# A change to a kernel

A Trainium2 kernel in raw Bass. Each change is traced through the code before it is run; then its result is given, and at the end why.

## The inputs

From the reference program:

~~~python
D_MODEL = 2048
BATCH = 1
SEQ = 256
DEPTH = 1
D_POOL = D_MODEL // 2
POOL_WINDOWS = (2, 4, 8, 16)
POOL_GROUPS = len(POOL_WINDOWS)
POOL_GW = D_POOL // POOL_GROUPS
D_HGRN = D_MODEL // 2
HGRN_HEAD_DIM = 128
HGRN_HEADS = D_HGRN // HGRN_HEAD_DIM
CHUNK = 64
D_IN = D_POOL + 4 * D_HGRN + 2 * D_MODEL
D_FF = ((8 * D_MODEL // 3 + 127) // 128) * 128
CONV_WIDTH = 3
PLE_DIM = 256
EPS = 1e-6
kernel_name = "hybrid_pool_hgrn2_gated_block"
_drawn_inputs = setup_inputs
def setup_inputs(seed: int = 0) -> dict:
    key = jax.random.key(seed)
    ks = jax.random.split(key, 24)
    f32 = jnp.float32
    def nrm(k, shape, scale):
        return jax.random.normal(k, shape, f32) * scale
    L = DEPTH
    return {
        "x": nrm(ks[0], (BATCH, SEQ, D_MODEL), 1.0),
        "p": nrm(ks[1], (DEPTH, BATCH, SEQ, PLE_DIM), 1.0),
        "ln_mix_w": 1.0 + nrm(ks[2], (L, D_MODEL), 0.02),
        "w_in": nrm(ks[3], (L, D_MODEL, D_IN), D_MODEL ** -0.5),
        "pool_mix_w": nrm(ks[4], (L, POOL_GROUPS, POOL_GW, POOL_GW), POOL_GW ** -0.5),
        "pool_scale": 1.0 + nrm(ks[5], (L, D_POOL), 0.02),
        "hgrn_lb_logits": nrm(ks[6], (DEPTH + 1, D_HGRN), 0.1),
        "hgrn_norm_w": 1.0 + nrm(ks[7], (L, D_HGRN), 0.02),
        "w_branch_a": nrm(ks[8], (L, D_POOL, D_MODEL), D_POOL ** -0.5),
        "w_branch_b": nrm(ks[9], (L, D_HGRN, D_MODEL), D_HGRN ** -0.5),
        "w_out": nrm(ks[10], (L, D_MODEL, D_MODEL), D_MODEL ** -0.5),
        "ln_ffn_w": 1.0 + nrm(ks[11], (L, D_MODEL), 0.02),
        "w_up": nrm(ks[12], (L, D_MODEL, 2 * D_FF), D_MODEL ** -0.5),
        "conv_w": nrm(ks[13], (L, CONV_WIDTH, 2 * D_FF), CONV_WIDTH ** -0.5),
        "conv_b": nrm(ks[14], (L, 2 * D_FF), 0.01),
        "w_down": nrm(ks[15], (L, D_FF, D_MODEL), D_FF ** -0.5),
        "ln_ple_w": 1.0 + nrm(ks[16], (L, D_MODEL), 0.02),
        "w_ple_gate": nrm(ks[17], (L, D_MODEL, D_MODEL), D_MODEL ** -0.5),
        "w_ple": nrm(ks[18], (L, PLE_DIM, D_MODEL), PLE_DIM ** -0.5),
        "ln_final_w": 1.0 + nrm(ks[19], (D_MODEL,), 0.02),
    }
def setup_inputs(seed=0):
    import zlib
    import numpy as np
    out = dict(_drawn_inputs(seed))
    spreads = {}
    factors = {'ln_mix_w': 3.473,
     'pool_scale': 59.1,
     'hgrn_norm_w': 78.232,
     'ln_ffn_w': 14.316,
     'conv_b': 27.988,
     'ln_ple_w': 200.0,
     'ln_final_w': 24.504,
     'w_ple_gate': 22.832,
     'p': 8.0,
     'w_ple': 8.0}
    for name, (base, spread) in spreads.items():
        noise = np.random.default_rng([zlib.crc32(name.encode()), seed]).standard_normal(out[name].shape)
        drawn = base * np.exp(spread * noise) if base else spread * noise
        out[name] = __import__('jax').numpy.asarray(drawn.astype(out[name].dtype))
    for name, factor in factors.items():
        out[name] = (out[name] * factor).astype(out[name].dtype)
    return out
~~~

## The kernel

This version passes the check below. Parts that the changes do not touch are left out, as marked.

~~~python
from contextlib import ExitStack
import concourse.bass as bass
import numpy as np
from concourse import mybir
ALU = mybir.AluOpType
ACT = mybir.ActivationFunctionType
AX_X = mybir.AxisListType.X
F32 = mybir.dt.float32
F32R = mybir.dt.float32r
I32 = mybir.dt.int32
P = 128
SEQ = 256
TB = SEQ // P
D = 2048
KD = D // P
D_POOL = 1024
D_HGRN = 1024
WINDOWS = (2, 4, 8, 16)
GW = D_POOL // len(WINDOWS)
HEADS = 8
CHUNK = 64
D_IN = D_POOL + 4 * D_HGRN + 2 * D
D_FF = ((8 * D // 3 + 127) // 128) * 128
KF = D_FF // P
PLE = 256
EPS = 1e-6
NCOL = 512
NQ = D // NCOL
FW = NCOL // 2
LAST_FW = D_FF % FW
HALVES = (64, 32, 16, 8, 4, 2, 1)
LN_MIN = 2.0 ** -64
RING = 4
LEAD = RING - 1
UK = KD // 2
UB = D_POOL // P // 2
UD = (KF + 1) // 2
NUP = (D_FF + FW - 1) // FW
MIX = 10 * UK
WOUT = MIX + NQ * 2 * (UK + UB)
UP = WOUT + NQ * UK
DOWN = UP + NUP * UK
GATE = DOWN + NQ * UD
UNITS = GATE + NQ * (UK + 1)
C_MIX = 10
C_WOUT = C_MIX + 4 * NQ
C_UP = C_WOUT + NQ
C_DOWN = C_UP + NUP
C_GATE = C_DOWN + NQ
COL_Q, COL_F, COL_I, COL_G = (D_POOL + j * D_HGRN for j in range(4))
COL_GA = D_POOL + 4 * D_HGRN
COL_GB = COL_GA + D
PROJ = [c + NCOL * g for g in range(2) for c in (COL_Q, COL_F, COL_I, COL_G)] + [0, NCOL]
END = [UK * (c + 1) for c in range(10)]
LEVEL0 = [END[4 * g + 1] + 5 + 2 * g for g in range(2)]
PV = [LEVEL0[g] + 26 for g in range(2)]
OBT = [PV[g] + 4 + 2 * g for g in range(2)]
def level_slot(g, l):
    return LEVEL0[g] + 3 * (l - 1)
def merge_slot(n, k):
    return MIX + n * 2 * (UK + UB) + (2 * UK - 1 if n and k == 0 else UK, 2 * UK, 2 * UK + UB, 2 * (UK + UB))[k]
def gate_unit(n, i, a=0):
    return MIX + n * 2 * (UK + UB) + 2 * i + a
OUT_ORDER = ([(i, a) for a in range(2) for i in range(2)] + [(i, a) for i in range(2, UK - 2) for a in range(2)]
             + [(i, a) for a in range(2) for i in range(UK - 2, UK)])
def out_unit(p, i, a=0):
    return WOUT + 2 * UK * p + OUT_ORDER.index((i, a))
def out_slot(n):
    return WOUT + 2 * UK * (n // 2) + 2 * UK - 2 + 2 * (n % 2)
X1_LAG = (2, 2, 1, 2)
def up_slot(j):
    return UP + UK * (j + 1)
def down_slot(n):
# ... lines 74 to 80 stand in the diff
N_OUTS = sum(map(len, OUT_AT))
SEVENS = ([gate_unit(n, i) for n in range(1, NQ) for i in GATES_AT] + [out_unit(p, i) for p in range(2) for i in OUT_AT[p]]
          + [down_unit(p, i) for p in range(2) for i in SEVEN_AT[p]])
SEVEN = {u: q for q, u in enumerate(SEVENS)}
OUT_FORMS = [2, 4, 3]
DOWN_FORMS = len(GATES_AT) + len(OUT_FORMS)
FORM = ([f for n in range(1, NQ) for f in range(len(GATES_AT))] + [len(GATES_AT) + OUT_FORMS.index(i) for p in range(2) for i in OUT_AT[p]]
        + [DOWN_FORMS + q for q in range(len(SEVENS) - N_GATES - N_OUTS)])
N_FORMS = FORM[-1] + 1
SUMS_AT = {MIX + 2 * UK - 5 + 3 * f: f for f in range(len(GATES_AT))}
SUMS_AT.update((WOUT + at, len(GATES_AT) + f) for f, at in enumerate([-12, -9, 12]))
SUMS_AT.update((max(u - 4, DOWN + UK), FORM[q]) for u, q in SEVEN.items() if u >= DOWN)
FIRST_FORM_AT = min(s for s in SUMS_AT if s >= DOWN)
# ... lines 94 to 100 stand in the diff
    return GATE + (UK + 1) * n + UK
def ple_slot(n):
    return gate_slot(n) + 1
def chunk_end(c):
    if c < C_MIX:
        return END[c]
    if c < C_WOUT:
        return merge_slot((c - C_MIX) // 4, (c - C_MIX) % 4)
    if c < C_UP:
        return out_slot(c - C_WOUT)
    if c < C_DOWN:
        return up_slot(c - C_UP)
    if c < C_GATE:
        return down_slot(c - C_DOWN)
    return (gate_slot, ple_slot)[(c - C_GATE) % 2]((c - C_GATE) // 2)
P_T = GATE + 4
X_TOK_AT = [gate_unit(NQ - 1, UK) + 2 * n + 4 for n in range(NQ)]
MIX_LAG = 7
PAD = max(WINDOWS)
SQ_AT = 6
MS_AT = SQ_AT + 4
STORE0 = MS_AT + 3
AUX_USES = sorted(
    [(MS_AT, "ms"), (STORE0 + 1, "qT0"), (END[4] + 2, "qT1")]
    + [(END[4 * g + 1] + 1, f"fT{g}") for g in range(2)]
    + [(LEVEL0[g] + 1, f"diag{g}") for g in range(2)]
    + [(level_slot(g, l) + 3, f"prod{g}.{l}") for g in range(2) for l in range(1, 9)]
    + [(PV[g], f"pv{g}") for g in range(2)]
    + [(OBT[g], f"obT{g}") for g in range(2)]
    + [(END[8 + g] + 1 + MIX_LAG * k, f"{('uT', 'mix')[k]}{g}") for g in range(2) for k in range(2)]
    + [(out_slot(n) + X1_LAG[n], f"x1T{n}") for n in range(NQ)]
    + [(UP + 5, "rB")]
)
AUX = {name: a for a, (_, name) in enumerate(AUX_USES)}
AUX_AT = {}
for _slot, _name in AUX_USES:
    AUX_AT.setdefault(_slot, []).append(_name)
assert len(AUX) == len(AUX_USES)
VECS = [("ln_mix", KD), ("ln_ffn", KD), ("ln_ple", KD), ("pool_scale", 8), ("hgrn_norm", 8), ("lb", 16)]
VCOL = {}
_n = 0
for _name, _rows in VECS:
    VCOL[_name] = _n
    _n += _rows
NVEC = _n
UP_PAIRS = (NUP - 2) // 2
X2_AT = {down_slot(n) + 2: n for n in range(NQ)}
MT_AT = {merge_slot(n, 3) + 2: n for n in range(NQ)}
GATES_COMBINE_AT = [gate_unit(n, GATES_AT[-1]) + 5 for n in range(NQ)]
OUT_COMBINE_AT = [out_unit(p, OUT_AT[p][-1]) + 5 for p in range(2)]
COMBINE_AT = [down_slot(2 * p) - 4 for p in range(2)]
SPLIT_TB = 3
def up_tile(j):
    return max(2 * j - 1, 0)
FILL = 312
def plus(base, per, it):
    return base if it is None else it * per + base
def build(nc, x, x_t, p_t, vecs, convs, w_in, pool_mix_w, w_branch_a, w_branch_b, w_out, w_up, w_down,
          w_ple_gate, w_ple, ln_final_w, ident_c, levels_c, counts_c, out):
    with ExitStack() as ctx:
        def sem(name):
            return ctx.enter_context(nc.semaphore(name))
        def sb(name, shape, dt=F32, where=ctx):
            return where.enter_context(nc.sbuf_tensor(name, shape, dt))
        ident = sb("ident", [P, P])
        vecT = sb("vecT", [P, NVEC])
        convT = sb("convT", [P, 4, 2 * KF])
        lbT = sb("lbT", [P, 2, HEADS])
        ssq = sb("ssq", [P, 4, TB, NQ])
# ... lines 170 to 183 left out
        xT = sb("xT", [P, KD, 2, SEQ], F32R)
        xT_hi, xT_lo = xT[:, :, 0, :], xT[:, :, 1, :]
        raw = sb("raw", [P, RING, 2, NCOL])
        w_hi = sb("w_hi", [P, RING, 2, NCOL], F32R)
        w_lo = sb("w_lo", [P, RING, 2, NCOL], F32R)
        early = ExitStack()
        x_all = sb("x_all", [P, KD + KD * SEQ], F32, early)
        ln_mix, x_raw = x_all[:, 0:KD], x_all[:, KD:].rearrange("p (k t) -> p k t", t=SEQ)
        early.close()
        mixer = ExitStack()
        yaT_hi = sb("yaT_hi", [P, 8, SEQ], F32R, mixer)
        yaT_lo = sb("yaT_lo", [P, 8, SEQ], F32R, mixer)
        obT_hi = sb("obT_hi", [P, 8, SEQ], F32R, mixer)
        obT_lo = sb("obT_lo", [P, 8, SEQ], F32R, mixer)
        pooling = ExitStack()
        wT = sb("wT", [P, 4, PAD + SEQ], F32, pooling)
        pooling.close()
        sig_a = sb("sig_a", [P, TB, NCOL], F32, mixer)
        sig_b = sb("sig_b", [P, TB, NCOL], F32, mixer)
        hg = ExitStack()
        tok = sb("tok", [P, TB, NCOL], F32, hg)
        qT = sb("qT", [P, 4, SEQ], F32, hg)
        kT = sb("kT", [P, 4, SEQ], F32, hg)
        bT = sb("bT", [P, 4, SEQ], F32, hg)
        dec = sb("dec", [P, 2, 4 * SEQ], F32, hg)
        scT = sb("scT", [P, 8, P], F32, hg)
        scX = sb("scX", [P, 4, P], F32, hg)
        v_tok = sb("v_tok", [P, TB, NCOL], F32, hg)
        g_tok = sb("g_tok", [P, TB, NCOL], F32, hg)
        scan_keep = sb("scan_keep", [P, P], F32, hg)
        levels = sb("levels", [P, len(HALVES), 2, P // 2], F32, hg)
        dT = sb("dT", [P, 4, SEQ], F32, hg)
        counts = sb("counts", [P, 4, PAD], F32, hg)
        uT = sb("uT", [P, 2, 4, PAD + SEQ], F32, hg)
        mixw = sb("mixw", [P, 4, 2, GW], F32, hg)
        hg.close()
        mg = ExitStack()
        mT_hi = sb("mT_hi", [P, KD, SEQ], F32R, mg)
        mT_lo = sb("mT_lo", [P, KD, SEQ], F32R, mg)
        m_tok = sb("m_tok", [P, TB, NCOL], F32, mg)
        mg.close()
        mixer.close()
        ffn = ExitStack()
        aT_hi = sb("aT_hi", [P, KF, SEQ], F32R, ffn)
        aT_lo = sb("aT_lo", [P, KF, SEQ], F32R, ffn)
        up_tmp = ExitStack()
        z = sb("z", [P, 4, SEQ], F32, up_tmp)
        cv = sb("cv", [P, 4, SEQ], F32, up_tmp)
        act_sig = sb("act_sig", [P, 2, SEQ], F32, up_tmp)
        act = sb("act", [P, 2, SEQ], F32, up_tmp)
        rB = sb("rB", [P, SEQ], F32, up_tmp)
        up_tmp.close()
        w_sums = sb("w_sums", [P, 4, NCOL], F32, ffn)
        a_sums = sb("a_sums", [P, 2, SEQ], F32, ffn)
        a_sums_hi = sb("a_sums_hi", [P, 2, 4, P], F32R, ffn)
        a_sums_lo = sb("a_sums_lo", [P, 2, 4, P], F32R, ffn)
        ffn.close()
        w_sums_hi, w_sums_lo = (xT[:, KD // 2 + 4 * k:KD // 2 + 4 * (k + 1), :, :].rearrange("p k h t -> p (k h t)")
                                .rearrange("p (a n) -> p a n", n=NCOL) for k in range(2))
        last = ExitStack()
        lnf = sb("lnf", [P, D], F32, last)
        sig_g = sb("sig_g", [P, TB, NCOL], F32, last)
        p_raw = sb("p_raw", [P, 2, SEQ], F32, last)
        pT_hi = sb("pT_hi", [P, 2, SEQ], F32R, last)
        pT_lo = sb("pT_lo", [P, 2, SEQ], F32R, last)
        last.close()
        main = ctx.enter_context(nc.psum_tensor("main", [P, 2, TB, NCOL], F32))
        aux = ctx.enter_context(nc.psum_tensor("aux", [P, 2, 2 * NCOL], F32))
# ... lines 252 to 258 stand in the diff
        raw_half = [sem(f"raw_half{r}") for r in range(RING)]
        junk_set, first_hi, hi_half, lo_half = map(sem, ("junk_set", "first_hi", "hi_half", "lo_half"))
        sq_part, sum_part = sem("sq_part"), sem("sum_part")
        const_in, vec_in, conv_in, tok_in, late_in, p_in, lnf_in, out_done = map(
            sem, ("const_in", "vec_in", "conv_in", "tok_in", "late_in", "p_in", "lnf_in", "out_done"))
        lb_ready, scan_keep_set, half_set = map(sem, ("lb_ready", "scan_keep_set", "half_set"))
        xT_hi_ready, xT_ready = map(sem, ("xT_hi_ready", "xT_ready"))
        tok_ready = sem("tok_ready")
        qT_ready, sig_f, gate_lin, gate_f, log_f, b_ready = map(
            sem, ("qT_ready", "sig_f", "gate_lin", "gate_f", "log_f", "b_ready"))
        arg_ready, dec_ready, qk_ready = map(sem, ("arg_ready", "dec_ready", "qk_ready"))
        arg_part = sem("arg_part")
        sc_zero, sc_ready, scX_ready = map(sem, ("sc_zero", "sc_ready", "scX_ready"))
        v_ready, g_sig, g_ready = map(sem, ("v_ready", "g_sig", "g_ready"))
        o_ready, o_sq, o_sum, o_ms, o_root, o_rstd, o_gated, o_normed = map(
            sem, ("o_ready", "o_sq", "o_sum", "o_ms", "o_root", "o_rstd", "o_gated", "o_normed"))
        obT_hi_ready, obT_ready = map(sem, ("obT_hi_ready", "obT_ready"))
        pad_set, uT_ready, sums_ready, means_ready, dT_ready, yaT_hi_ready, yaT_ready = map(
            sem, ("pad_set", "uT_ready", "sums_ready", "means_ready", "dT_ready", "yaT_hi_ready", "yaT_ready"))
        gates_ready, gated, m_ready, mT_hi_ready, mT_ready = map(
            sem, ("gates_ready", "gated", "m_ready", "mT_hi_ready", "mT_ready"))
        x_new, sq_ready, ms_sum, ms_ready, root_ready, rstd_ready = map(
            sem, ("x_new", "sq_ready", "ms_sum", "ms_ready", "root_ready", "rstd_ready"))
        z_half, z_read, z_ready, conv0, conv1, conv2, sig_u, prod_u, act_ready, aT_hi_ready, aT_ready = map(
            sem, ("z_half", "z_read", "z_ready", "conv0", "conv1", "conv2", "sig_u", "prod_u", "act_ready", "aT_hi_ready", "aT_ready"))
        pT_hi_ready, pT_ready, sig_ready, emb_ready, y_pre = map(
            sem, ("pT_hi_ready", "pT_ready", "sig_ready", "emb_ready", "y_pre"))
        w_diffs, w_summed, w_sums_hi_ready, w_sums_ready, w_sums_done = map(
            sem, ("w_diffs", "w_summed", "w_sums_hi_ready", "w_sums_ready", "w_sums_done"))
        a_joined, a_sum_part, a_summed, a_sums_hi_ready, a_sums_ready = map(
            sem, ("a_joined", "a_sum_part", "a_summed", "a_sums_hi_ready", "a_sums_ready"))
        x2_turned, copied, combined = map(sem, ("x2_turned", "copied", "combined"))
        m_turned, gate_sums = sem("m_turned"), sem("gate_sums")
        gate_done, ple_done, end_sq, base_sum, base_ready, end_ms, end_root, end_rstd = map(
            sem, ("gate_done", "ple_done", "end_sq", "base_sum", "base_ready", "end_ms", "end_root", "end_rstd"))
        y_low, y_high = sem("y_low"), sem("y_high")
        newton = sem("newton")
        def row_tiles(w):
            return w[0].rearrange("(k p) n -> p k n", p=P)
        w_in_v, w_a_v, w_b_v, w_out_v = map(row_tiles, (w_in, w_branch_a, w_branch_b, w_out))
        w_up_v, w_down_v, w_pg_v, w_ple_v = map(row_tiles, (w_up, w_down, w_ple_gate, w_ple))
        def aux_flat(name):
            return aux[:, AUX[name] % 2, :]
        def aux_blocks(name, n=4):
            return aux[:, AUX[name] % 2, 0:n * SEQ].rearrange("p (b t) -> p b t", t=SEQ)
        def aux_arrived(eng, name, it=None):
# ... lines 305 to 311 stand in the diff
            eng.wait_ge(units_done, plus(chunk_end(c), 2 * UK, it))
        def main_acc(c, tb, width=NCOL):
            if C_MIX <= c < C_WOUT and (c - C_MIX) % 4 >= 2:
                return aux[:, 1 - (c - C_MIX) % 2, tb * NCOL:tb * NCOL + width]
            return main[:, c % 2, tb, 0:width]
        def gate_product(k):
            return aux[:, 1 - k % 2, (k // 2) * NCOL:(k // 2 + 1) * NCOL]
        def m_blocks():
            return aux[:, 0, :].rearrange("p (b t) -> p b t", t=SEQ)
        def sums_parts(q):
            if q < N_GATES:
                return gate_sums_hi, gate_sums_lo
            return w_sums_hi, w_sums_lo
        def form_place(f):
            return 2 if f == 2 else f % 2
        def form_parts(f):
            if f == 2:
                return [t[:, KD - 4:KD - 2, :].rearrange("p k (h t) -> p (k h) t", t=P) for t in (mT_hi, mT_lo)]
            return a_sums_hi[:, f % 2], a_sums_lo[:, f % 2]
        def form_before(f):
            return max(e for e in range(f) if form_place(e) == form_place(f))
        def down_acc(n, tb):
            return main[:, n, tb, :] if n < 2 else aux[:, n - 2, tb * NCOL:(tb + 1) * NCOL]
        def product(p, k):
            return main[:, k // 2, k % 2, :] if p else aux[:, k // 2, (k % 2) * NCOL:(k % 2 + 1) * NCOL]
        def x2_blocks(n):
            flat = main[:, n, :, :].rearrange("p b n -> p (b n)") if n < 2 else aux[:, n - 2, :]
            return flat.rearrange("p (b t) -> p b t", t=SEQ)
        def last_ple(b):
            return main[:, (C_GATE + 1) % 2, 1 - b, 0:FW]
        def up_acc(j, b=slice(0, 4)):
            banks = aux[:].rearrange("p a (b n) -> p (a b) n", n=NCOL) if j % 2 else main[:].rearrange("p a b n -> p (a b) n")
            return banks[:, b, :]
        def width_of(u, it):
            return 2 * LAST_FW if it is None and UP <= u < UP + UK else NCOL
        def cols(n):
            return slice(n * NCOL, (n + 1) * NCOL)
        def in_time(tb):
            return slice(2 * P - 1, P - 1, -1) if tb else slice(0, P)
        def groups(ap, m):
            return ap.rearrange("p h (n a m) -> p h n a m", a=2, m=m)
        def keys_and_queries(l):
            e = dec[:, l % 2, :].rearrange("p (k h t) -> p k h t", k=2, h=4)
            return [groups(e[:, k], HALVES[l - 1]) for k in range(2)]
        def first_and_second(t, l):
            return [groups(t[:, :, tb * P:(tb + 1) * P], HALVES[l - 1]) for tb in range(TB)]
        def halves(ap, m):
            return ap.rearrange("p (n a m) -> p n a m", a=2, m=m)
        bT_flat = bT[:].rearrange("p h t -> p (h t)")
        kT_flat = kT[:].rearrange("p h t -> p (h t)")
        qT_flat = qT[:].rearrange("p h t -> p (h t)")
        o_heads = dec[:, 0, :].rearrange("p (b n) -> p b n", b=TB)
        block = ctx.enter_context(nc.Block())
        @block.sync
        def _(sp):
            def slot_split(u, it=None):
                if u >= RING:
                    lo_arrived(sp, u - RING, it)
                if u - RING in SEVEN and it is None:
                    sp.wait_ge(w_summed, 2 * (SEVEN[u - RING] + 1))
            def rows(u, w, k, col):
                slot_split(u)
                n = min(2, w.shape[1] - k)
                sp.dma_start(raw[:, u % RING, 0:n, :], w[:, k:k + n, col:col + NCOL]).then_inc(raw_full[u % RING], 32)
            def up_unit(u, k, col, width, it=None):
                def src(c):
                    at = slice(c, c + width) if it is None else bass.ds(it * (2 * FW) + c, width)
                    return w_up_v[:, k:k + 2, at]
                slot_split(u, it)
                sp.dma_start(raw[:, u % RING, :, 0:width], src(col)).then_inc(raw_full[u % RING], 16)
                sp.dma_start(raw[:, u % RING, :, width:2 * width], src(D_FF + col)).then_inc(raw_full[u % RING], 16)
# ... lines 383 to 386 left out
            def x_tok_piece(u):
                if u in X_TOK_AT:
                    n = X_TOK_AT.index(u)
                    sp.wait_ge(w_sums_done, 2 * N_GATES)
                    sp.dma_start(x_tok[:, :, cols(n)], x_v[:, :, cols(n)]).then_inc(tok_in, 16)
            def half_rows(u):
                slot_split(u)
                at = slice(PROJ[0], PROJ[0] + NCOL)
                if u:
                    sp.dma_start(raw[:, u % RING, 0, :], w_in_v[:, 2 * u, at]).then_inc(raw_half[u % RING], 16)
                sp.dma_start(raw[:, u % RING, 1, :], w_in_v[:, 2 * u + 1, at]).then_inc(raw_full[u % RING], 32)
# ... lines 398 to 402 left out
            for u in range(UK, MIX):
                rows(u, w_in_v, 2 * (u % UK), PROJ[u // UK])
# ... lines 405 to 411 left out
            for n in range(NQ):
                if n:
                    for i in range(UK):
                        for col in (COL_GA, COL_GB):
                            rows(u, w_in_v, 2 * i, col + n * NCOL)
                            u += 1
                for w, k, col in ((w_in_v, UK, COL_GA), (w_in_v, UK, COL_GB), (w_a_v, UB, 0), (w_b_v, UB, 0))[2 if n else 0:]:
                    for i in range(k):
                        rows(u, w, 2 * i, col + n * NCOL)
                        x_tok_piece(u)
                        u += 1
            for p in range(2):
                for i, a in OUT_ORDER:
                    rows(u, w_out_v, 2 * i, (2 * p + a) * NCOL)
# ... lines 426 to 436 left out
            for p in range(2):
                for i in range(UD):
                    for a in range(2):
                        rows(u, w_down_v, 2 * i, (2 * p + a) * NCOL)
                        u += 1
            for n in range(NQ):
                for i in range(UK):
                    rows(u, w_pg_v, 2 * i, n * NCOL)
# ... lines 445 to 449 left out
                rows(u, w_ple_v, 0, n * NCOL)
# ... lines 451 to 468 left out
        def _(pe):
# ... lines 470 to 515 left out
            def row_tile(u, c, i, n, hi, lo, k, a, tb, width=NCOL, tiles=2):
# ... lines 517 to 519 left out
                wh = w_hi[:, u % RING, a, 0:width]
                wl = w_lo[:, u % RING, a, 0:width]
# ... lines 522 to 531 left out
            def first_row_tile():
                wh, wl = w_hi[:, 0, 0, :], w_lo[:, 0, 0, :]
# ... lines 534 to 576 left out
            def ring_tile(u, t):
                return w_hi[:, u % RING, t, :], w_lo[:, u % RING, t, :]
# ... lines 579 to 589 left out
            def down_seven(u, p, i, a):
                q = SEVEN[u - a]
                first, end = i == SEVEN_AT[p][0], i == SEVEN_AT[p][-1]
# ... lines 593 to 605 left out
            def down_sums(u, p, i, half):
                q = SEVEN[u]
                first, end = i == SEVEN_AT[p][0], i == SEVEN_AT[p][-1]
# ... lines 609 to 688 left out
            def up_rows(j, u, i, it=None, blocks=4):
# ... lines 690 to 694 left out
                def long_rows():
                    for a in range(2):
                        k = 2 * i + a
                        for b in range(blocks):
                            mm = pe.matmul(up_acc(j, b), w_hi[:, u % RING, a, b * P:(b + 1) * P],
                                           xT[:, k, :, :].rearrange("p h t -> p (h t)"), start=(k == 0), stop=(k == KD - 1))
                    return mm
                def short_rows():
                    for a in range(2):
                        k = 2 * i + a
                        for b in range(blocks):
                            mm = pe.matmul(up_acc(j, b)[:, 0:SEQ], w_lo[:, u % RING, a, b * P:(b + 1) * P], xT[:, k, 0, :],
# ... lines 707 to 831 left out
            for n in range(NQ):
# ... lines 833 to 855 left out
                for k, (hi, lo) in enumerate(((yaT_hi, yaT_lo), (obT_hi, obT_lo))):
# ... lines 857 to 892 left out
            for p in range(2):
# ... lines 894 to 897 left out
                for i in range(UD):
                    if p == 0:
                        pe.wait_ge(aT_ready, min(i + 2, NUP))
                    for a in range(2):
                        if i in SEVEN_AT[p]:
# ... lines 903 to 923 left out
            for tb in range(TB):
# ... lines 925 to 938 left out
                for b in range(2):
# ... lines 940 to 942 left out
                    for a in range(2):
                        wh, wl = (w[:, (u + SPLIT_TB) % RING, a, b * FW:(b + 1) * FW] for w in (w_hi, w_lo))
# ... lines 945 to 950 left out
        def _(ac):
            def split_hi(u, it=None):
                if u >= UNITS:
                    return
                ac.wait_ge(raw_full[u % RING], plus(32 * (u // RING + 1), 32 * (2 * UK // RING), it))
                if u >= RING:
                    ac.wait_ge(units_done, plus(u - RING + 1, 2 * UK, it))
                w = width_of(u, it)
                if it is None and u - 1 in SEVEN:
                    ac.activation(w_hi[:, u % RING, 1, :], raw[:, u % RING, 1, :], ACT.Copy).then_inc(hi_full, 1)
                    return
                ac.activation(w_hi[:, u % RING, :, 0:w], raw[:, u % RING, :, 0:w], ACT.Copy).then_inc(hi_full, 1)
                if it is None and u in LO_BY_DMA:
                    ac.activation(w_lo[:, u % RING, :, :], raw[:, u % RING, :, :], ACT.Copy, scale=-1.0).then_inc(hi_negated, 1)
# ... lines 965 to 983 left out
            def half_hi(u):
                ac.wait_ge(raw_half[u % RING], 16 * (u // RING + 1))
                if u >= RING:
                    ac.wait_ge(units_done, u - RING + 1)
                ac.activation(w_hi[:, u % RING, 0, :], raw[:, u % RING, 0, :], ACT.Copy).then_inc(hi_half, 1)
                ac.wait_ge(raw_full[u % RING], 32 * (u // RING + 1))
                ac.activation(w_hi[:, u % RING, 1, :], raw[:, u % RING, 1, :], ACT.Copy).then_inc(hi_full, 1)
# ... lines 991 to 1100 left out
            def slot(s):
# ... lines 1102 to 1116 left out
                for n in range(1, NQ):
# ... lines 1118 to 1122 left out
                    for k, sig in enumerate((sig_a, sig_b)):
# ... lines 1124 to 1128 left out
                for p in range(2):
                    if s == OUT_COMBINE_AT[p] - 1:
                        done = 2 * (N_GATES + sum(map(len, OUT_AT[:p + 1])))
# ... lines 1132 to 1180 left out
            ac.dma_start(raw[:, 0, 0, :], w_in_v[:, 0, PROJ[0]:PROJ[0] + NCOL]).then_inc(raw_half[0], 16)
# ... lines 1182 to 1185 left out
            ac.activation(w_hi[:, 0, 1, :], raw[:, 0, 1, :], ACT.Copy).then_inc(hi_full, 1)
# ... lines 1187 to 1229 left out
        def _(dve):
            def split_lo(u, it=None):
                if u >= UNITS or (it is None and u in LO_BY_DMA):
# ... lines 1233 to 1235 left out
                if it is None and u - 1 in SEVEN:
                    dve.tensor_tensor(w_lo[:, u % RING, 1, :], raw[:, u % RING, 1, :], w_hi[:, u % RING, 1, :].bitcast(F32),
                                      ALU.subtract).then_inc(lo_full, 1)
                    return
                dve.tensor_tensor(w_lo[:, u % RING, :, 0:w], raw[:, u % RING, :, 0:w], w_hi[:, u % RING, :, 0:w].bitcast(F32),
                                  ALU.subtract).then_inc(lo_full, 1)
            def half_lo(u):
                dve.wait_ge(hi_half, u)
                dve.tensor_tensor(w_lo[:, u % RING, 0, :], raw[:, u % RING, 0, :], w_hi[:, u % RING, 0, :].bitcast(F32),
                                  ALU.subtract).then_inc(lo_half, 1)
                dve.wait_ge(hi_full, u + 1)
                dve.tensor_tensor(w_lo[:, u % RING, 1, :], raw[:, u % RING, 1, :], w_hi[:, u % RING, 1, :].bitcast(F32),
                                  ALU.subtract).then_inc(lo_full, 1)
            def sum_rows(q):
# ... lines 1250 to 1252 left out
                dve.tensor_tensor(x_raw[:, 0:4, :], x_raw[:, 0:4, :], x_raw[:, 4 * q:4 * q + 4, :], ALU.add).then_inc(sum_part, 1)
                if q == 3:
                    for n in (2, 1):
                        dve.wait_ge(sum_part, 5 - n)
                        dve.tensor_tensor(x_raw[:, 0:n, :], x_raw[:, 0:n, :], x_raw[:, n:2 * n, :], ALU.add).then_inc(sum_part, 1)
# ... lines 1258 to 1274 left out
            def rsqrt(ms, first, tmp, dst, done):
                step(dve.tensor_tensor(tmp, first, first, ALU.mult))
                step(dve.scalar_tensor_tensor(out=tmp, in0=tmp, scalar=-0.5, in1=ms, op0=ALU.mult, op1=ALU.mult))
                dve.scalar_tensor_tensor(out=dst, in0=tmp, scalar=1.5, in1=first, op0=ALU.add, op1=ALU.mult).then_inc(done, 1)
            def mean_square(norm):
# ... lines 1280 to 1282 left out
                dve.tensor_scalar(st[:, 1, :], st[:, 2, :], 1.0 / D, EPS, ALU.mult, ALU.add).then_inc(ms_ready, 1)
# ... lines 1284 to 1286 left out
            def exponents(g, l):
# ... lines 1288 to 1302 left out
                else:
# ... lines 1304 to 1312 left out
                    dve.tensor_tensor(ev[:, :, 0, :], ev[:, :, 0, :], end1, ALU.add)
                    dve.tensor_tensor(ev[:, :, 2, :], bv[:, :, 2, :], end2, ALU.add).then_inc(arg_ready, 1)
# ... lines 1315 to 1333 left out
            def hgrn(g, s):
                c = 4 * g
                if s == END[c + 1] + 2:
                    dve.wait_ge(sig_f, 2 * (g + 1))
                    for h in range(4):
                        lb, oml = (lbT[:, k, 4 * g + h:4 * g + h + 1] for k in range(2))
                        dve.tensor_scalar(kT[:, h, :], kT[:, h, :], oml, None, ALU.mult)
                        last_op = dve.tensor_scalar(bT[:, h, :], bT[:, h, :], oml, lb, ALU.mult, ALU.add)
# ... lines 1342 to 1344 left out
                if s == END[c + 1] + 4:
                    dve.wait_ge(log_f, g + 1)
                    dve.wait_ge(scan_keep_set, 2)
                    for h in range(4):
                        for tb in range(TB):
                            b = bT[:, h, in_time(tb)]
                            last_op = dve.tensor_tensor_scan(b, scan_keep[:], b, 0.0, ALU.mult, ALU.add)
# ... lines 1352 to 1366 left out
                if s == PV[g] + 1:
# ... lines 1368 to 1372 left out
                    dve.tensor_scalar(nrm[:, 1, :], nrm[:, 2, :], 1.0 / P, EPS, ALU.mult, ALU.add).then_inc(o_ms, 1)
# ... lines 1374 to 1382 left out
            def window_sums(g, step):
# ... lines 1384 to 1393 left out
                dve.tensor_tensor(dst[:, :, PAD:], src[:, :, PAD:], src[:, :, PAD - d:PAD - d + SEQ], ALU.add).then_inc(sums_ready, 1)
# ... lines 1395 to 1413 left out
            def up_post(j, i, it=None):
                nf = 2 if j else 1
                f0 = lambda f: slice(f, f + 1) if it is None else bass.ds(it * 4 + f, 1)
                if i == 0:
                    dve.wait_ge(z_half, plus(j + 1, 2, it))
                    zs, acc = z[:, 0:2 * nf, :], up_acc(j, slice(0, 2 * nf))
                    dve.tensor_tensor(zs, acc[:, :, 0:SEQ], zs, ALU.add).then_inc(z_read, 1)
# ... lines 1421 to 1423 left out
                if i == 2:
                    dve.wait_ge(conv0, plus(j + 1, 2, it))
                    for tap, done in ((1, conv1), (0, conv2)):
                        d = 2 - tap
                        for b in range(2 * nf):
                            f = up_tile(j) + b % nf + KF * (b // nf)
                            last_op = dve.scalar_tensor_tensor(
                                out=cv[:, b, d:SEQ], in0=z[:, b, 0:SEQ - d], scalar=convT[:, tap, f0(f)],
                                in1=cv[:, b, d:SEQ], op0=ALU.mult, op1=ALU.add)
# ... lines 1433 to 1443 left out
            def weight_diffs(u):
                q, a, b = SEVEN[u], u % RING, u % RING + 1
                if q:
                    dve.wait_ge(w_sums_ready, 2 * q)
                dve.tensor_tensor(w_sums[:, 0:2, :], raw[:, b, 0:2, :], raw[:, a:b + 1, 0, :], ALU.subtract).then_inc(w_diffs, 1)
                dve.wait_ge(w_diffs, q + 1)
                dve.tensor_tensor(w_sums[:, 2, :], raw[:, b, 1, :], w_sums[:, 0, :], ALU.subtract).then_inc(w_summed, 1)
                dve.wait_ge(w_summed, 2 * q + 1)
                dve.tensor_tensor(w_sums[:, 3, :], raw[:, a, 1, :], w_sums[:, 2, :], ALU.subtract).then_inc(w_summed, 1)
            def join_parts(f):
# ... lines 1454 to 1459 left out
                else:
                    u = SEVENS[FORM.index(f)]
# ... lines 1462 to 1469 left out
                dve.tensor_tensor(a_sums[:], hi[:, k:k + 2, :].bitcast(F32), lo[:, k:k + 2, :].bitcast(F32),
                                  ALU.add).then_inc(a_joined, 1)
            def act_sums(q):
# ... lines 1473 to 1476 left out
                dve.tensor_tensor(a22, a21, a22, ALU.add).then_inc(a_sum_part, 1)
# ... lines 1478 to 1495 left out
            def add_up(out, a, b):
                combines[0] += 1
                return dve.tensor_tensor(out, a, b, ALU.add).then_inc(combined, 1)
# ... lines 1499 to 1512 left out
            def sum_gates(n, k):
# ... lines 1514 to 1516 left out
                for tb in range(TB):
                    dve.tensor_tensor((sig_a, sig_b)[k][:, tb, :], main[:, k, tb, :], t[2 * tb + k], ALU.add).then_inc(gate_sums, 1)
            def out_add(n):
                chunk_done(dve, C_WOUT + n)
                dve.wait_ge(combined, combines[0])
                for tb in range(TB):
                    dve.tensor_tensor(x_tok[:, tb, cols(n)], main_acc(C_WOUT + n, tb), x_tok[:, tb, cols(n)], ALU.add).then_inc(x_new, 1)
            def combine(p, part, out=False):
# ... lines 1525 to 1527 left out
                def add(out, a, b):
                    combines[0] += 1
                    return dve.tensor_tensor(out, a, b, ALU.add).then_inc(combined, 1)
                if part == 0:
# ... lines 1532 to 1534 left out
                    add(x_tok[:, 0, c0], t[0], x_tok[:, 0, c0])
                    add(t[0], p6, t[0])
                if part == 1:
                    dve.wait_ge(combined, combines[0])
                    add(t[1], p5, t[0])
                    add(t[2], p7, t[0])
                if part == 2:
                    dve.wait_ge(combined, combines[0])
                    add(t[3], p5, t[2])
                    add(x_tok[:, 0, c1], x_tok[:, 0, c1], t[1])
                if part == 3:
# ... lines 1546 to 1548 left out
                    add(x_tok[:, 1, c0], x_tok[:, 1, c0], t[2])
                    add(x_tok[:, 1, c1], x_tok[:, 1, c1], t[3])
# ... lines 1551 to 1554 left out
            def slot(s):
# ... lines 1556 to 1562 left out
                if s in GATES_COMBINE_AT[1:]:
                    combine_gates(GATES_COMBINE_AT.index(s), 0)
# ... lines 1565 to 1602 left out
                if s == 10:
                    dve.wait_ge(lb_ready, 2)
                    dve.tensor_scalar(lbT[:, 1, :], lbT[:, 0, :], -1.0, 1.0, ALU.mult, ALU.add).then_inc(lb_ready, 1)
                if s == MS_AT + 1:
                    aux_arrived(dve, "ms")
                    dve.tensor_scalar(st[:, 1, :], aux_flat("ms")[:, 0:TB], 1.0 / D, EPS, ALU.mult, ALU.add).then_inc(ms_ready, 1)
# ... lines 1609 to 1628 left out
                for n in range(NQ):
# ... lines 1630 to 1635 left out
                    if s == merge_slot(n, 3):
# ... lines 1637 to 1639 left out
                        dve.tensor_tensor(m_tok[:], sig_a[:], sig_b[:], ALU.add).then_inc(m_ready, 1)
                    for norm, c, at, name, vec in ((1, C_WOUT + n, out_slot(n), f"x1T{n}", "ln_ffn"),
                                                   (2, C_DOWN + n, down_slot(n), f"x2T{n}", "ln_ple")):
                        if s == at:
                            if norm == 2:
                                chunk_done(dve, c)
                                dve.wait_ge(combined, combines[0])
                                for tb in range(TB):
                                    dve.tensor_tensor(x_tok[:, tb, cols(n)], down_acc(n, tb), x_tok[:, tb, cols(n)],
                                                      ALU.add).then_inc(x_new, 1)
# ... lines 1650 to 1655 left out
                    if s == ple_slot(n) and n < NQ - 1:
# ... lines 1657 to 1660 left out
                        for tb in range(TB):
                            dve.wait_ge(emb_ready, 2 * n + tb + 1)
                            dve.tensor_tensor(x_tok[:, tb, cols(n)], x_tok[:, tb, cols(n)], sig_g[:, tb, :], ALU.add).then_inc(x_new, 1)
# ... lines 1664 to 1668 left out
                    if s == ple_slot(n) + 3 and n == NQ - 2:
# ... lines 1670 to 1672 left out
                        dve.tensor_scalar(base[:, 1, :], base[:, 0, :], 1.0 / D, EPS, ALU.mult, ALU.add).then_inc(base_ready, 1)
# ... lines 1674 to 1682 left out
            dve.tensor_copy(w_hi[:, 0, 0, :], raw[:, 0, 0, :]).then_inc(first_hi, 1)
            dve.wait_ge(first_hi, 1)
            dve.tensor_tensor(w_lo[:, 0, 0, :], raw[:, 0, 0, :], w_hi[:, 0, 0, :].bitcast(F32), ALU.subtract).then_inc(lo_half, 1)
            x_lo(0)
            dve.wait_ge(hi_full, 1)
            dve.tensor_tensor(w_lo[:, 0, 1, :], raw[:, 0, 1, :], w_hi[:, 0, 1, :].bitcast(F32), ALU.subtract).then_inc(lo_full, 1)
# ... lines 1689 to 1700 left out
            def end_embed(tb, at, count, ple):
# ... lines 1702 to 1705 left out
                dve.tensor_tensor(xs, xs, sig, ALU.add).then_inc(x_new, 1)
            def end_mean(tb, b, src, dst, count, done):
                dve.wait_ge(end_sq, count)
                dve.scalar_tensor_tensor(out=dst, in0=ssq_end[:, tb, b:b + 1], scalar=1.0 / D, in1=src,
                                         op0=ALU.mult, op1=ALU.add).then_inc(done, 1)
# ... lines 1711 to 1713 left out
                rsqrt(st[:, 1, t], st[:, 0, t], st[:, 3, t], rstd[:, 3, t], end_rstd)
                dve.wait_ge(end_rstd, tb + 1)
            def end_scale(tb):
                xs = x_tok[:, tb, cols(NQ - 2)]
                dve.tensor_scalar(xs, xs, rstd[:, 3, tb:tb + 1], None, ALU.mult).then_inc(y_high, 1)
                xs = x_tok[:, tb, cols(NQ - 1)]
                dve.scalar_tensor_tensor(out=xs, in0=xs, scalar=rstd[:, 3, tb:tb + 1], in1=lnf[:, cols(NQ - 1)],
                                         op0=ALU.mult, op1=ALU.mult).then_inc(y_high, 1)
            dve.wait_ge(base_ready, 1)
            dve.wait_ge(ple_done, 1)
            dve.wait_ge(sig_ready, 2 * NQ - 1)
            end_embed(0, slice(0, NCOL), 1, main_acc(C_GATE + 1, 0))
            end_mean(0, 0, base[:, 1, 0:1], st[:, 1, 0:1], 1, end_ms)
            end_rsqrt(0)
            dve.wait_ge(y_pre, TB * (NQ - 1))
            end_scale(0)
            dve.wait_ge(ple_done, 2)
            dve.wait_ge(sig_ready, 2 * NQ)
            end_embed(1, slice(0, FW), 2, last_ple(0))
            dve.wait_ge(ple_done, 3)
            end_embed(1, slice(FW, NCOL), 3, last_ple(1))
            end_mean(1, 0, base[:, 1, 1:2], base[:, 0, 1:2], 2, base_sum)
            dve.wait_ge(base_sum, 2)
            end_mean(1, 1, base[:, 0, 1:2], st[:, 1, 1:2], 3, end_ms)
            end_rsqrt(1)
            end_scale(1)
        @block.gpsimd
        def _(pool):
            def power(base, dst, done):
                pool.tensor_tensor(dst, base, minus_half[:, 0:base.shape[1]], ALU.pow).then_inc(done, 1)
            def root(norm):
                pool.wait_ge(ms_ready, norm + 1)
                power(st[:, 1, :], st[:, 0, :], root_ready)
            pool.memset(minus_half[:], -0.5).then_inc(half_set, 1)
            for t in (uT[:, 0], uT[:, 1], wT[:]):
                pool.memset(t[:, :, 0:PAD], 0.0).then_inc(pad_set, 1)
            pool.memset(scan_keep[:], 1.0).then_inc(scan_keep_set, 1)
            pool.wait_ge(scan_keep_set, 1)
            pool.memset(scan_keep[:].rearrange("p (n m) -> p n m", m=CHUNK)[:, :, 0:1], 0.0).then_inc(scan_keep_set, 1)
            pool.wait_ge(half_set, 1)
            root(0)
            for g in range(2):
                if g:
                    pool.wait_ge(aux_ready, AUX["pv0"] + 1)
                pool.memset(scT[:], 0.0).then_inc(sc_zero, 1)
                for l in range(1, 9):
                    pool.wait_ge(dec_ready, 8 * g + l)
                    if l < 8:
                        (keys, queries), k, q = keys_and_queries(l), first_and_second(kT, l), first_and_second(qT, l)
                        for tb in range(TB):
                            to = keys[:, :, :, tb, :]
                            pool.tensor_tensor(to, to, k[tb][:, :, :, tb, :], ALU.mult)
                            to = queries[:, :, :, 1 - tb, :]
                            last_op = pool.tensor_tensor(to, to, q[tb][:, :, :, 1 - tb, :], ALU.mult)
                        last_op.then_inc(qk_ready, 1)
                    else:
                        e = halves(dec[:, l % 2, :], P)
                        pool.tensor_tensor(e[:, :, 0, :], e[:, :, 0, :], halves(kT_flat, P)[:, :, 0, :], ALU.mult)
                        pool.tensor_tensor(e[:, :, 1, :], e[:, :, 1, :], halves(qT_flat, P)[:, :, 1, :], ALU.mult).then_inc(qk_ready, 1)
                pool.wait_ge(o_ms, g + 1)
                power(nrm[:, 1, :], nrm[:, 0, :], o_root)
                pool.wait_ge(g_ready, 2 * (g + 1))
                pool.tensor_tensor(dec[:, 0, :], dec[:, 0, :], g_tok[:].rearrange("p b n -> p (b n)"), ALU.mult).then_inc(o_gated, 1)
            def product(j, nf, it=None):
                pool.wait_ge(conv2, plus(j + 1, 1, it))
                pool.tensor_tensor(act[:, 0:nf, :], cv[:, 0:nf, :], cv[:, nf:2 * nf, :], ALU.mult).then_inc(prod_u, 1)
            root(1)
            product(0, 1)
            with pool.Fori(0, NUP - 1) as it:
# ... lines 1783 to 1789 stand in the diff
                power(st[:, 1, tb:tb + 1], st[:, 0, tb:tb + 1], end_root)
_INS = ["w_in", "pool_mix_w", "w_branch_a", "w_branch_b", "w_out", "w_up", "w_down", "w_ple_gate", "w_ple", "ln_final_w"]
def laid_out(inputs):
    v = {n: np.asarray(inputs[n]) for n in ("x", "p", "ln_mix_w", "ln_ffn_w", "ln_ple_w", "pool_scale", "hgrn_norm_w",
                                            "hgrn_lb_logits", "conv_w", "conv_b")}
    rows = [v[n].reshape(-1, P) for n in ("ln_mix_w", "ln_ffn_w", "ln_ple_w", "pool_scale", "hgrn_norm_w", "hgrn_lb_logits")]
    conv = np.concatenate([v["conv_w"][0], v["conv_b"]], 0).reshape(4, 2 * KF, P)
    turned = np.concatenate([v["x"][0, 0:P], v["x"][0, :P - 1:-1]], 0)
    return {"x": v["x"], "x_t": np.concatenate([v["ln_mix_w"].reshape(KD, P).T, turned.T.reshape(KD, P, SEQ).transpose(1, 0, 2).reshape(P, KD * SEQ)], 1),
            "p_t": v["p"][0, 0].T.reshape(2, P, SEQ).transpose(1, 0, 2),
            "vecs": np.concatenate(rows, 0).T, "convs": conv.transpose(2, 0, 1)}
def shape_constants():
    s, t = np.arange(P)[:, None], np.arange(P)[None, :]
    masks = []
    for m in HALVES:
        same, left = s // (2 * m) == t // (2 * m), s % (2 * m) < m
        masks.append(np.stack([(same & left)[:, np.arange(P) % (2 * m) >= m], (same & ~left)[:, np.arange(P) % (2 * m) < m]], 1))
    counts = [[w / min(t + 1, w) for t in range(PAD)] for w in WINDOWS]
    return (np.eye(P, dtype=np.float32), np.stack(masks, 1).astype(np.float32),
            np.broadcast_to(np.asarray(counts, np.float32), (P, 4, PAD)))
def kernel(**inputs):
    import concourse.bacc as bacc
    from concourse.bass_utils import run_bass_kernel_spmd
    nc = bacc.Bacc("TRN2", target_bir_lowering=False, num_devices=1)
    arrays, args = {}, []
    constants = dict(zip(("ident_c", "levels_c", "counts_c"), shape_constants()))
    for name, a in list(laid_out(inputs).items()) + [(n, inputs[n]) for n in _INS] + list(constants.items()):
        a = np.ascontiguousarray(a)
        arrays[f"in_{name}"] = a
        args.append(nc.dram_tensor(f"in_{name}", a.shape, mybir.dt.from_np(a.dtype), kind="ExternalInput").ap())
    out = nc.dram_tensor("out_0", (1, SEQ, D), F32, kind="ExternalOutput").ap()
    build(nc, *args, out)
    r = run_bass_kernel_spmd(nc, [arrays], core_ids=[0])
    return r.results[0]["out_0"]
~~~

## The check

Each version is built for the chip and then run in the instruction-level simulator with its race detector on. The run must end, and the outputs must be finite and agree with the reference within bounds. A version can fail by a data race, a semaphore race, a deadlock, NaN or inf, wrong values, a read of memory that it has not written, or a refusal by the build. The simulator fills memory that was never written with NaN and refuses most reads of bytes that still belong to an earlier tile. The race detector takes semaphore waits and drains, with what follows from them, as order. Queue order serves between TensorE's matmuls and transposes, except in the row-tile case below; on another engine it does not order a compute instruction's write after an earlier compute instruction's read, whatever the distance. It also counts as data races, when nothing orders them, two engines on one PSUM bank and 32-partition quadrant, reads included; two matmuls from different row tiles of one tiling mode into one bank and quadrant; and two Pool instructions in which different Q7 cores both read or both write the same 16 partitions, the cores being counted from each operand's start partition. A wait on an engine's compute instruction covers its earlier compute instructions. Most reads of SBUF or PSUM bytes last written under another tensor's name are refused, padding included.

## Change 1, to the kernel above

~~~diff
--- before.py
+++ after.py
@@ -74,7 +74,7 @@
     return DOWN + 2 * UD * (n // 2) + 2 * UD - 1 + n % 2
 def down_unit(p, i, a=0):
     return DOWN + 2 * UD * p + 2 * i + a
-SEVEN_AT = ((5, 8, 11, 14, 17), (5, 8, 11, 14, 17))
+SEVEN_AT = ((5, 8, 11, 14, 17), (3, 6, 9, 12, 14, 17))
 GATES_AT = (1, 3, 5)
 OUT_AT = ((2, 4), (3,))
 N_GATES = len(GATES_AT) * (NQ - 1)
@@ -94,7 +94,7 @@
 N_SEVEN = [N_GATES + N_OUTS + len(SEVEN_AT[0]), len(SEVENS)]
 COMBINED_OUT = 4 * (NQ - 1)
 COMBINED0 = COMBINED_OUT + 16
-LO_BY_DMA = [down_unit(p, i, 1) for p in range(2) for i in (6, 9, 12, 15, 18)]
+LO_BY_DMA = [down_unit(p, i, 1) for p, rows in enumerate([(6, 9, 12, 15, 18), (4, 5, 7, 8, 10, 11, 13, 16, 18)]) for i in rows]
 def lo_split(u):
     return u + 1 - sum(v <= u for v in LO_BY_DMA)
 def gate_slot(n):
@@ -252,7 +252,7 @@
         raw_full = [sem(f"raw_full{r}") for r in range(RING)]
         hi_full = sem("hi_full")
         lo_full = sem("lo_full")
-        hi_negated, lo_added = sem("hi_negated"), sem("lo_added")
+        hi_negated, lo_added = sem("hi_negated"), [sem(f"lo_added{r}") for r in range(RING)]
         units_done = sem("units_done")
         aux_ready = sem("aux_ready")
         x_in = [sem(f"x_in{i}") for i in range(UK)]
@@ -305,7 +305,7 @@
             eng.wait_ge(aux_ready, plus(AUX[name] + 1, 2, it))
         def lo_arrived(eng, u, it=None):
             if it is None and u in LO_BY_DMA:
-                eng.wait_ge(lo_added, 16 * (LO_BY_DMA.index(u) + 1))
+                eng.wait_ge(lo_added[u % RING], 16 * sum(v <= u and v % RING == u % RING for v in LO_BY_DMA))
             else:
                 eng.wait_ge(lo_full, plus(lo_split(u), 2 * UK, it))
         def chunk_done(eng, c, it=None):
@@ -1783,7 +1783,7 @@
                 product(1, 2, it)
             for k, u in enumerate(LO_BY_DMA):
                 pool.wait_ge(hi_negated, k + 1)
-                pool.dma_start(w_lo[:, u % RING, :, :], raw[:, u % RING, :, :], accum_op=ALU.add).then_inc(lo_added, 16)
+                pool.dma_start(w_lo[:, u % RING, :, :], raw[:, u % RING, :, :], accum_op=ALU.add).then_inc(lo_added[u % RING], 16)
             root(2)
             for tb in range(TB):
                 pool.wait_ge(end_ms, tb + 1)
~~~

### Trace

1. Hunks in order.
   - `SEVEN_AT[1]` becomes (3, 6, 9, 12, 14, 17), six rows instead of five.
   - `LO_BY_DMA` for p=1 becomes (4, 5, 7, 8, 10, 11, 13, 16, 18).
   - `lo_added` becomes four semaphores, one per ring slot.
   - `lo_arrived` waits on the semaphore of slot `u % RING`, with a count over that slot.
   - The Pool accumulate DMA increments the semaphore of its slot.

2. Constants. D_FF=5504, KF=43, UD=22, NUP=22, MIX=80, WOUT=176, UP=208, DOWN=384, GATE=472. `down_unit(1,i,a)` = 428+2i+a. The new seven units are 434, 440, 446, 452, 456, 462. The p=1 DMA units are 437, 439, 443, 445, 449, 451, 455, 461, 465. No DMA row is a seven row, so no unit takes both paths. `b = u % RING + 1` stays at 1 or 3, because every seven unit is even.

3. Do the derived tables still fit? N_GATES=9, N_OUTS=3, so SEVENS has 23 entries and FORM ends at 6+10=16. The sums slots for p=1 are u-4: 430, 436, 442, 448, 452, 458. For p=0 they are 392, 396, 402, 408, 414. All are distinct, so no dictionary key is overwritten. `N_SEVEN` follows `len(SEVENS)`.

4. Is a form's place overwritten early? Places alternate by `f % 2`. Form 11 (slot 430) replaces form 9, used at 413 to 415. Form 15 (slot 452) replaces form 13, used at 447 to 449. Form 16 (slot 458) replaces form 14, used at 453 to 455. Each old use precedes the new slot, so the spacing causes no cycle. The guarding waits are left out.

5. Are the weight sums too close? Rows 12 and 14 are four units apart. `weight_diffs` waits `w_sums_ready >= 2*q` before rewriting `w_sums`, and `w_summed` is counted by q. The gate rows (1, 3, 5) also lie four units apart in `gate_unit`. On the raw side, `slot_split(u)` waits `w_summed >= 2*(SEVEN[u-RING]+1)`: loading 438 waits for q of 434, which is 17, so 36. The load of 439 follows that wait on the same queue, so raw of 435 is covered too.

6. DMA counts, first trips: p=0 units 397, 403, 409, 415, 421 lie in slots 1, 3, 1, 3, 1. Unit 397 waits `lo_added[1] >= 16`; 403 waits `lo_added[3] >= 16`; 421 waits slot 1 for 48. In p=1, 437 (slot 1) waits 64, 439 (slot 3) waits 48, 443 (slot 3) waits 64, 445 (slot 1) waits 80. Last, 465 (slot 1) waits 128 after 449 at 96 and 461 at 112; slot 3 ends with 451 at 80 and 455 at 96. The totals are 8 and 6 DMAs, 14 in all, matching the list.

7. Can a wait be met by another DMA's partial increments? The Trainium skill's DMA page warns that two DMAs in flight sharing a semaphore can meet a wait early. 437 and 439 may both be in flight, but on different semaphores. 443 shares slot 3 with 439: `split_hi(443)` waits `units_done >= 440`, so unit 439 is finished on PE, which needed its low part. 443's negation and DMA therefore follow 439's completion. The same argument holds for 445 and 449.

8. Data order of a DMA unit. ACT waits raw and the PE release, writes w_lo negated, then increments `hi_negated`. Pool waits k+1, and both run in ascending unit order. The sync engine's reload of raw waits through `lo_arrived(sp, u - RING)`. `lo_split(438)` subtracts the 6 DMA units up to 437, and `split_lo` skips exactly those, so `lo_full` agrees. Semaphores grow by three, below the 256 on the core, of which some are reserved. The operands are the same w_lo and raw slices as before, so engine and memory legality are unaffected.

9. PSUM at the earlier first seven. `product(1,k)` uses all four main banks. `x2_blocks(0)` and `x2_blocks(1)` also lie in main, turned at X2 slots 429 and 430. The first product now comes at 434 instead of 438. Is main copied out by then? The guard in `down_seven` and the copy slots are left out. ACT's advance is gated by `units_done`; a copy up to three slots after the turning would still have a slot number below 434, but this alone does not hold PE back. A guard phrased on `first` moves with `SEVEN_AT`, but this remains open.

10. The end of p=1: the last seven is 462 and 463, and `COMBINE_AT[1]` = 471-4 = 467, the same distance as before. The w_sums parts live in xT tiles 8 to 15; x2 groups 0 and 1 fill tiles 0 to 7, groups 2 and 3 come after 471. No overlap arises.

11. Forecast: no fault follows from the printed lines. The riskiest new access is the product into main at unit 434 after the x2 transposes, whose closing line is left out; the riskiest printed one is the overlapping accumulate DMAs, closed by `lo_added[u % RING]` with the `units_done` wait in `split_hi`. A pass is likeliest, with a deadlock or bank race at 434 as the alternative.

Verdict before the run: it passes the check (chance of passing: 75 in 100).

### Result

The version passed the check. It also gave the right result on a Trainium2 chip.

## Why change 1 passed

A near version failed with a semaphore race:

~~~text
SemaphoreRace: SP (I-891) waits for semaphore $107 lo_added >= 96, which can be met by Pool (I-10494) (incremented it to 96) and also by Pool (I-10496) (incremented it to 112): on hardware the wait may pass after either.
~~~

From that version to this one:

~~~diff
--- before.py
+++ after.py
@@ -253,5 +253,5 @@
         hi_full = sem("hi_full")
         lo_full = sem("lo_full")
-        hi_negated, lo_added = sem("hi_negated"), sem("lo_added")
+        hi_negated, lo_added = sem("hi_negated"), [sem(f"lo_added{r}") for r in range(RING)]
         units_done = sem("units_done")
         aux_ready = sem("aux_ready")
@@ -306,5 +306,5 @@
         def lo_arrived(eng, u, it=None):
             if it is None and u in LO_BY_DMA:
-                eng.wait_ge(lo_added, 16 * (LO_BY_DMA.index(u) + 1))
+                eng.wait_ge(lo_added[u % RING], 16 * sum(v <= u and v % RING == u % RING for v in LO_BY_DMA))
             else:
                 eng.wait_ge(lo_full, plus(lo_split(u), 2 * UK, it))
@@ -1784,5 +1784,5 @@
             for k, u in enumerate(LO_BY_DMA):
                 pool.wait_ge(hi_negated, k + 1)
-                pool.dma_start(w_lo[:, u % RING, :, :], raw[:, u % RING, :, :], accum_op=ALU.add).then_inc(lo_added, 16)
+                pool.dma_start(w_lo[:, u % RING, :, :], raw[:, u % RING, :, :], accum_op=ALU.add).then_inc(lo_added[u % RING], 16)
             root(2)
             for tb in range(TB):
~~~

The riskiest place is two accumulate DMAs in flight at once. Units 437 and 439 are now two apart: `split_hi(439)` waits only for `units_done >= 436`, so the DMA of 437 need not be complete. With the single `lo_added`, the sixth DMA (437) brings the count to 96 and the seventh (439) to 112. The message names exactly those values for an SP wait of 96, likely `lo_arrived(sp, 437)` before unit 441 is loaded.

The rule is in the message and in the Trainium skill's DMA page: increments of two DMAs in flight on one semaphore can together meet a wait early. `.then_inc(lo_added[u % RING], 16)` puts 437 on slot 1 and 439 on slot 3. Within a slot, the next DMA follows `units_done` at least past the earlier unit: 443 needs 440 (439 finished), 449 needs 446 (445 finished). PE's wait for the low part is left out, so that link is likely, supported by the clean run.

The passing kernel before the change had its DMA units at least six apart within a half. For 403, `split_hi` waits for 400, past 397's 398, which protected its single semaphore.

The trace in hindsight. The forecast was right, and step 7, with the counts of step 6, decided it: 437 and 439 in flight on different semaphores, same-slot DMAs ordered by `units_done`. The recount gives the same units, eight DMAs in slot 1 and six in slot 3.

Steps 4 and 9 rested on left-out guards. "A copy up to three slots after the turning" in step 9 was a guess about lines that are not printed. The pass settles for the simulator the doubt about main at unit 434 and the form spacing. Step 7 also assumed PE's wait for the low part. Step 11 gave the unit 434 doubt more weight than the semaphore, which is where the near version broke.

To carry over. When more ring units are completed by DMA, compare the distance between consecutive DMA units with the distance that the ring's release wait enforces. If two can be in flight and a wait counts only the first of them, check that they increment different semaphores and that each wait's count covers only its own slot.
